# A change to a kernel

A Trainium2 kernel in Tile. Each change is traced through the code before it is run; then its result is given, and at the end why.

## The inputs

From the reference program:

~~~python
D_MODEL = 1024
BATCH = 1
SEQ = 512
DEPTH = 2
GRID_W = 64
CTX_LEN = 256
ROPE_THETA = 10000.0
NORM_EPS = 1e-6
SUBLN_EPS = 1e-5
LN_EPS = 1e-5
Q_BLOCK = 128
A_GROUPS = 8
A_WIDTH = D_MODEL // 2
A_GROUP_DIM = A_WIDTH // A_GROUPS
A_CHUNK = 128
B_HEADS = 4
B_HEAD_DIM = 64
B_V_DIM = 2 * B_HEAD_DIM
B_WIDTH = B_HEADS * B_V_DIM
B_QK = B_HEADS * 2 * B_HEAD_DIM
EVEN_IN = 3 * A_WIDTH + 2 * B_QK + 2 * B_WIDTH
EVEN_MIX = A_WIDTH + B_WIDTH
EVEN_SPLITS = (A_WIDTH, 2 * A_WIDTH, 3 * A_WIDTH, 3 * A_WIDTH + B_QK,
               3 * A_WIDTH + 2 * B_QK, 3 * A_WIDTH + 2 * B_QK + B_WIDTH)
C_HEADS = 8
C_NOPE = 128
C_ROPE = 64
C_V = 128
C_Q_RANK = 256
C_KV_RANK = 128
C_WIDTH = C_HEADS * C_V
ODD_IN = C_Q_RANK + C_KV_RANK + C_ROPE + C_WIDTH
ODD_SPLITS = (C_Q_RANK, C_Q_RANK + C_KV_RANK, C_Q_RANK + C_KV_RANK + C_ROPE)
N_EVEN = (DEPTH + 1) // 2
N_ODD = DEPTH // 2
kernel_name = 'hybrid_gmlp_diffattn_mla_prefix_dit'
F32 = jnp.float32
~~~

The reference program's inputs, by name, type and shape:

~~~text
x: float32 [1, 512, 1024]
c: float32 [1, 1024]
ctx: float32 [1, 256, 1024]
c_ctx: float32 [1024]
norm_w: float32 [2, 1024]
ada_w: float32 [2, 1024, 3072]
ada_b: float32 [2, 3072]
even_w_in: float32 [1, 1024, 3584]
a_ws: float32 [1, 8, 128, 128]
a_bs: float32 [1, 8, 128]
a_ln_w: float32 [1, 512]
a_ln_b: float32 [1, 512]
b_lq1: float32 [1, 64]
b_lk1: float32 [1, 64]
b_lq2: float32 [1, 64]
b_lk2: float32 [1, 64]
b_subln_w: float32 [1, 128]
even_w_out: float32 [1, 1024, 1024]
odd_w_in: float32 [1, 1024, 1472]
c_q_norm_w: float32 [1, 256]
c_wq_b: float32 [1, 256, 1536]
c_kv_norm_w: float32 [1, 128]
c_wkv_b: float32 [1, 128, 2048]
odd_w_out: float32 [1, 1024, 1024]
final_w: float32 [1024]
~~~

## The kernel

This version passes the check below.

~~~python
import math
from contextlib import ExitStack, contextmanager, nullcontext
import numpy as np
import concourse.bass as bass
import concourse.tile as tile
from concourse import mybir
from concourse.masks import make_identity
from concourse._compat import with_exitstack
F32 = mybir.dt.float32
F32R = mybir.dt.float32r
AF = mybir.ActivationFunctionType
ALU = mybir.AluOpType
AX = mybir.AxisListType
PSUM = bass.MemoryType.PSUM
P = 128
D = 1024
NL = 512
NC_ = 256
NT = 768
LAM_INIT = 0.8 - 0.6 * math.exp(-0.3 * 0)
ROT = [i ^ 16 for i in range(32)]
NO_SYNC = mybir.DependencyInfo(mybir.DependencyClass.NoSync, mybir.DependencyReason.DATA)
C_SCALE = 192.0 ** -0.5
@with_exitstack
def tile_backbone(ctx: ExitStack, tc: tile.TileContext, a: dict, out: bass.AP):
    nc = tc.nc
    PE, ACT, DVE, POOL, SP = nc.tensor, nc.scalar, nc.vector, nc.gpsimd, nc.sync
    cst = ctx.enter_context(tc.tile_pool(name="cst", bufs=1))
    wp = ctx.enter_context(tc.tile_pool(name="wp", bufs=3))
    sp = ctx.enter_context(tc.tile_pool(name="sp", bufs=2))
    ps_mm = ctx.enter_context(tc.tile_pool(name="ps_mm", bufs=2, space=PSUM))
    ps_s = ctx.enter_context(tc.tile_pool(name="ps_s", bufs=2, space=PSUM))
    ps_t = ctx.enter_context(tc.tile_pool(name="ps_t", bufs=2, space=PSUM))
    n_ = [0]
    def nm(s):
        n_[0] += 1
        return f"{s}_{n_[0]}"
    def pool(name, side):
        return tc.alloc_tile_pool(name=name, bufs=1, side=side, reuse_waits="tile")
    def til(pl, shape, dt, tag, bufs=1):
        return pl.tile(shape, dt, tag=tag, name=nm(tag), bufs=bufs)
    def mm_ps():
        return ps_mm.tile([P, 512], F32, tag="mm", name=nm("mm"))
    def tr_ps():
        return ps_t.tile([P, 512], F32, tag="tr", name=nm("tr"))
    def small(n=8):
        return sp.tile([P, n], F32, tag=f"s{n}", name=nm("s"), bufs=12 if n == 8 else 2)
    def split(src, h, l, scale=None, eng=None):
        if scale is None:
            ACT.activation(h, src, AF.Copy)
            (eng or DVE).tensor_tensor(l, src, h.bitcast(F32), op=ALU.subtract)
        else:
            ACT.activation(h, src, AF.Copy, scale=scale)
            DVE.scalar_tensor_tensor(l, src, scale, h.bitcast(F32), op0=ALU.mult, op1=ALU.subtract)
    def silu2(dst, src):
        ACT.activation(dst, src, AF.Tanh, scale=0.5)
        DVE.scalar_tensor_tensor(dst, dst, 1.0, src, op0=ALU.add, op1=ALU.mult)
    def mm3(ps, lhs, rhs, first, last):
        (lh, ll), (rh, rl) = lhs, rhs
        PE.matmul(ps, lh, rh, start=first, stop=False)
        PE.matmul(ps, lh, rl, start=False, stop=False)
        PE.matmul(ps, ll, rh, start=False, stop=last)
    @contextmanager
    def in_order(*engines):
        traced = nc.cur_bb.bb.instructions
        n = len(traced)
        yield
        last = {}
        for i in traced[n:]:
            if i.engine in [e.engine for e in engines]:
                if i.engine in last:
                    tc.add_manual_dep(i, last[i.engine], NO_SYNC, reason="in_order")
                last[i.engine] = i.name
    def const(name, shape):
        t = cst.tile(shape, F32, name=name + "_sb")
        SP.dma_start(t, a[name])
        return t
    def fill(pl, tag, n):
        pl.tile([P, n], F32, tag=tag, name=tag)
    fill(cst, "fill0", 96)
    ident = cst.tile([P, P], F32, name="ident")
    cvec = const("cvec", [P, 8, 2])
    fill(cst, "fill1", 64)
    fill(sp, "fill3", 64)
    p_xt = pool("xt", "left")
    p_mix = pool("mix", "left")
    p_bg = pool("bg", "left")
    p_fill = pool("fill", "right")
    fill(p_fill, "fill2", 136)
    p_in = pool("in", "right")
    xq = [til(p_in, [P, 6, 256], F32, "x", 4) for _ in range(4)]
    def load_x(j, t0, n):
        SP.dma_start(xq[j][:, t0:t0 + n, :], a["x"][j][:, t0:t0 + n, :])
    def load_raw(src):
        raw = wp.tile([P, 1024], F32, tag="raw", name=nm("wr"), bufs=2)
        SP.dma_start(raw, src)
        return raw
    def load_ada(n, pl, bufs):
        res = []
        for c in range(4):
            w = til(pl, [P, 2, 512], F32, "ada", bufs)
            SP.dma_start(w, a["ada"][n, c].rearrange("p (k n) -> p k n", k=2))
            res.append(w)
        return res
    for j in range(4):
        load_x(j, 0, 4)
    adab = const("adab", [P, 2, 6, 4])
    normw = const("normw", [P, 2, 8])
    wch = a["ew"]
    w0 = load_raw(wch[0])
    adaw = [load_ada(0, p_in, 12)]
    for j in range(4):
        load_x(j, 4, 2)
    adaw.append(load_ada(1, p_in, 12))
    make_identity(nc, ident)
    ones = cst.tile([P, 1], F32, name="ones")
    DVE.memset(ones, 1.0)
    mhalf = cst.tile([P, 32], F32, name="mhalf")
    DVE.memset(mhalf, -0.5)
    def rsqrt(dst, src, n):
        return POOL.tensor_tensor(dst, src, mhalf[:, :n], op=ALU.pow)
    c32 = til(p_bg, [P, 8, 32], F32, "c32")
    POOL.memset(c32, 0.0)
    ACT.activation(c32[:, :, :2], cvec, AF.Silu)
    AD = cst.tile([P, 2, 6, 4, 2], F32, name="AD")
    gT = cst.tile([P, 2, 8, 2], F32, name="gT")
    adab1 = cst.tile([P, 2, 4, 2], F32, name="adab1")
    def shift_of(li, kt, v):
        return AD[:, li, kt // 2, kt % 2, v:v + 1]
    def ada_chunk(li, j, ws):
        ps = tr_ps()
        for kt in range(8):
            for b in range(4):
                PE.matmul(ps[32 * b:32 * b + 32, :P], c32[:, kt, :], ws[kt // 2][:, kt % 2, b * P:(b + 1) * P],
                          start=kt == 0, stop=kt == 7)
        row = til(p_bg, [P, P], F32, "arow", 2)
        DVE.tensor_copy(row, ps[:, :P])
        ps = tr_ps()
        PE.transpose(ps[:, :P], row, ident)
        r = ps[:, :P].rearrange("p (b v) -> p b v", b=4)[:, :, :2]
        def wide(x):
            n = x.shape[1]
            return x.unsqueeze(2).to_broadcast([P, n, 2])
        if j < 4:
            DVE.tensor_tensor(AD[:, li, j, :2, :], r[:, :2], wide(adab[:, li, j, :2]), op=ALU.add)
            g = gT[:, li, 2 * j:2 * j + 2, :]
            DVE.tensor_tensor(g, r[:, 2:], wide(adab1[:, li, j, :]), op=ALU.add)
            DVE.tensor_tensor(g, g, wide(normw[:, li, 2 * j:2 * j + 2]), op=ALU.mult)
        else:
            DVE.tensor_tensor(AD[:, li, j, :, :], r, wide(adab[:, li, j, :]), op=ALU.add)
    ada_rest = [(0, 4), (0, 5)] + [(1, j) for j in range(6)]
    ada_loaded = []
    def ada_ahead():
        if len(ada_loaded) < 8:
            li, j = ada_rest[len(ada_loaded)]
            ada_loaded.append((li, j, load_ada(6 * li + j, p_a, 7)))
    ada_done = [0]
    def ada_step():
        if ada_done[0] < 8:
            ada_chunk(*ada_loaded[ada_done[0]])
            ada_done[0] += 1
            ada_ahead()
    def gate_rows(g, li, v):
        for j in range(2):
            ps = tr_ps()
            for b in range(4):
                PE.transpose(ps[:, b * P:(b + 1) * P], AD[:, li, 4 + j, b, v:v + 1].to_broadcast([P, P]), ident)
            DVE.tensor_scalar(g[:, j * 512:(j + 1) * 512], ps, 0.5, None, op0=ALU.mult)
    def ssq_quarter(xt, acc, j, t0, n):
        for t in range(t0, t0 + n):
            jk = sp.tile([P, 256], F32, tag="junk", name=nm("junk"))
            ACT.activation(jk, xt[:, t, :], AF.Square, accum_out=acc[:, t * 4 + j:t * 4 + j + 1])
    def rstd_of(acc, t0, n, marks=None):
        s = small(8)
        DVE.tensor_reduce(s[:, :n], acc[:, t0 * 4:(t0 + n) * 4].rearrange("p (t j) -> p t j", j=4), axis=AX.X, op=ALU.add)
        r = small(8)
        m = DVE.tensor_scalar(s[:, :n], s[:, :n], 1.0 / D, 1e-6, op0=ALU.mult, op1=ALU.add)
        p = rsqrt(r[:, :n], s[:, :n], n)
        if marks is not None:
            marks += [m.ins, p.ins]
        return r
    def rows_of(pl, r, n):
        rb = til(pl, [P, n * P], F32, f"rb{n}")
        ps = tr_ps()
        for t in range(n):
            PE.transpose(ps[:, t * P:(t + 1) * P], r[:, t:t + 1].to_broadcast([P, P]), ident)
        DVE.tensor_copy(rb, ps[:, :n * P])
        return rb
    def modulate(pl, li, xt, j, rb, xh, xl, v):
        t0, n = ((0, 4), (4, 2))[v]
        cols = slice(t0 * P, (t0 + n) * P)
        for i in range(2):
            kt = 2 * j + i
            ps = tr_ps()
            for t in range(n):
                PE.transpose(ps[:, t * P:(t + 1) * P], xt[:, t0 + t, i * P:(i + 1) * P], ident)
            m = til(pl, [P, NL], F32, "xm", 2)[:, :n * P]
            DVE.scalar_tensor_tensor(m, ps[:, :n * P], gT[:, li, kt, v:v + 1], rb, op0=ALU.mult, op1=ALU.mult)
            ACT.activation(xh[:, i, cols], m, AF.Identity, bias=shift_of(li, kt, v), scale=1.0)
            DVE.scalar_tensor_tensor(xl[:, i, cols], m, shift_of(li, kt, v), xh[:, i, cols].bitcast(F32),
                                     op0=ALU.add, op1=ALU.subtract)
    def load_w(src, pl=None, nb=0, eng=POOL, tags=("wo", "wo"), after=None):
        raw = load_raw(src)
        with tc.issue_after(after) if after else nullcontext():
            return split_w(raw, pl, nb, eng, tags)
    def split_w(raw, pl=None, nb=0, eng=POOL, tags=("wo", "wo")):
        if pl is None:
            h, l = (wp.tile([P, 1024], F32R, tag="w" + s, name=nm("w" + s)) for s in "hl")
        else:
            h, l = (til(pl, [P, 1024], F32R, t, nb) for t in tags)
        split(raw, h, l, eng=eng)
        return h, l
    def load_w256(srcs, pl=None, nb=0, eng=POOL, after=None):
        return [[x.rearrange("p (k n) -> p k n", k=4) for x in load_w(s, pl, nb, eng, after=after)] for s in srcs]
    def proj_tok(XT, w, pairs, evac):
        for p in pairs:
            ps = mm_ps().rearrange("p (i n) -> p i n", i=2)
            for i in range(2):
                t = 2 * p + i
                for kt in range(8):
                    XH, XL = XT[kt // 2]
                    s = (slice(None), kt % 2, slice(t * P, (t + 1) * P))
                    wh, wl = w[kt // 4]
                    mm3(ps[:, i, :], (XH[s], XL[s]), (wh[:, kt % 4, :], wl[:, kt % 4, :]), kt == 0, kt == 7)
            evac(p, ps)
    def proj_feat(XT, w, spans):
        h, l = (x.rearrange("p (k n) -> p k n", k=8) for x in w)
        res = []
        for t0, n in spans:
            ps = mm_ps()
            for kt in range(8):
                XH, XL = XT[kt // 2]
                s = (slice(None), kt % 2, slice(t0, t0 + n))
                mm3(ps[:, :n], (h[:, kt, :], l[:, kt, :]), (XH[s], XL[s]), kt == 0, kt == 7)
            res.append(ps[:, :n])
        return res
    SPANS = ((0, NL), (NL, NC_))
    def rope(pl, raw, dst):
        sh = til(pl, [P, NL], F32, "sh")
        DVE.stream_shuffle(sh, raw, ROT)
        POOL.tensor_tensor(dst, raw, cos, op=ALU.mult)
        POOL.tensor_tensor(sh, sh, sin, op=ALU.mult)
        DVE.tensor_tensor(dst, dst, sh, op=ALU.add)
    def half(r0):
        return slice(r0, r0 + 64)
    def stack_q(pl, q, n):
        qs = til(pl, [P, 2, n], F32R, "qs", 2)
        for m in range(2):
            a_, b_ = half(64 * m), half(64 - 64 * m)
            ACT.activation(qs[a_, m, :], q[a_, :n], AF.Copy)
            DVE.tensor_tensor(qs[b_, m, :], q[a_, :n], qs[a_, m, :].bitcast(F32), op=ALU.subtract)
        return qs
    def softmax_exp(S, e, sm, col, K):
        nmx = small(8)
        v = S if K == NT else S[:, :1, :]
        w = 384 if K == NT else 256
        DVE.tensor_reduce(nmx[:, :1], v[:, :, :w], axis=AX.XY, op=ALU.max, negate=True)
        ACT.activation(e.rearrange("p (c k) -> p c k", k=w), v[:, :, :w], AF.Exp, bias=nmx[:, :1],
                       scale=1.0, accum_out=sm[:, col:col + 1])
    def s_chunks(K):
        return ((0, 0, 384), (1, 384, 384)) if K == NT else ((0, NL, 256),)
    acc = small(24)
    def ssq_vector(j, t):
        jk = til(p_in, [P, 256], F32, "jk", 2)
        DVE.scalar_tensor_tensor(jk, xq[j][:, t, :], 1.0, xq[j][:, t, :], op0=ALU.mult, op1=ALU.mult,
                                 accum_out=acc[:, t * 4 + j:t * 4 + j + 1])
    for j in range(4):
        ssq_quarter(xq[j], acc, j, 0, 2)
        for t in range(2, 4):
            ssq_vector(j, t)
    marks = []
    rs = [rstd_of(acc, 0, 4, marks)]
    POOL.tensor_scalar(adab1, adab[:, :, :4, 2:], 1.0, None, op0=ALU.add)
    with tc.issue_after(marks[1]):
        ws_in = [split_w(w0)]
    def normalise(j, v):
        t0, n = ((0, 4), (4, 2))[v]
        for t in range(n):
            x_ = xq[j][:, t0 + t, :]
            ACT.activation(x_, x_, AF.Copy, scale=rs[v][:, t:t + 1])
    def modulate_in(j, v, i, xh, xl):
        t0, n = ((0, 4), (4, 2))[v]
        cols = slice(t0 * P, (t0 + n) * P)
        kt = 2 * j + i
        ps = tr_ps()[:, :n * P]
        for t in range(n):
            PE.transpose(ps[:, t * P:(t + 1) * P], xq[j][:, t0 + t, i * P:(i + 1) * P], ident)
        m = til(p_in, [P, NL], F32, "xm", 2)[:, :n * P]
        g = gT[:, 0, kt, v:v + 1]
        h = ACT.activation(xh[:, i, cols], ps, AF.Identity, bias=shift_of(0, kt, v), scale=g)
        if v == 0:
            DVE.tensor_scalar(m, ps, g, shift_of(0, kt, v), op0=ALU.mult, op1=ALU.add)
        else:
            ACT.activation(m, ps, AF.Identity, bias=shift_of(0, kt, v), scale=g)
        DVE.tensor_tensor(xl[:, i, cols], m, xh[:, i, cols].bitcast(F32), op=ALU.subtract)
        return h
    avb = [mm_ps() for _ in range(2)]
    for _ in range(2):
        S = ps_s.tile([P, 2, 512], F32, tag="S", name=nm("S"))
        avb += [S[:, c, :] for c in range(2)]
    XT = [tuple(til(p_xt, [P, 2, NT], F32R, f"x{s}{j}") for s in "hl") for j in range(4)]
    def adapt(j):
        ada_chunk(0, j, adaw[j])
        for v in range(2):
            for i in range(2):
                modulate_in(j, v, i, *XT[j])
    def av_part(j, w, ts):
        xh, xl = XT[j]
        wh, wl = w
        for t in ts:
            for i in range(2):
                s = (slice(None), i, slice(t * P, (t + 1) * P))
                mm3(avb[t], (xh[s], xl[s]), (wh[:, i, :], wl[:, i, :]), j == 0 and i == 0, j == 3 and i == 1)
    normalise(0, 0)
    ada_chunk(0, 0, adaw[0])
    for i in range(2):
        modulate_in(0, 0, i, *XT[0])
    for q in range(4):
        ssq_quarter(xq[q], acc, q, 4, 1)
        ssq_vector(q, 5)
    rs.append(rstd_of(acc, 4, 2))
    normalise(0, 1)
    for i in range(2):
        modulate_in(0, 1, i, *XT[0])
    for j in range(4):
        if j < 3:
            for v in range(2):
                normalise(j + 1, v)
        w = [x.rearrange("p (k n) -> p k n", k=2) for x in ws_in[j]]
        av_part(j, w, range(4))
        if j < 3:
            ws_in.append(load_w(wch[j + 1]))
            if j < 2:
                adaw.append(load_ada(j + 2, p_in, 12))
            adapt(j + 1)
        av_part(j, w, range(4, 6))
    p_in.release()
    p_a = pool("pa", "right")
    cos = const("cos", [P, NL])
    sin = const("sin", [P, NL])
    absT = const("absT", [P, 8])
    subw = const("subw", [P, 1])
    lnwb = til(p_a, [P, 2, 512], F32, "lnwb")
    SP.dma_start(lnwb, a["lnwb"])
    DVE.tensor_scalar(subw, subw, 1.0 - LAM_INIT, None, op0=ALU.mult)
    gav = [til(p_a, [P, 512], F32, "gav", 6) for _ in range(6)]
    for t in range(6):
        ACT.activation(gav[t], avb[t], AF.Gelu)
    vnh, vnl = (til(p_a, [P, 6, 512], F32R, "vn" + s) for s in "hl")
    mv = til(p_a, [P, 64, 2], F32, "mv")[:, :6, :]
    for t in range(6):
        st = small(8)
        DVE.bn_stats(st[:, :6], gav[t])
        DVE.bn_aggr(mv[:, t, :], st[:, :6])
    lrs = small(8)
    lva = small(8)
    DVE.tensor_scalar(lva[:, :6], mv[:, :, 1], 1e-5, None, op0=ALU.add)
    rsqrt(lrs[:, :6], lva[:, :6], 6)
    for t in range(6):
        v = gav[t]
        DVE.tensor_scalar(v, v, mv[:, t, 0:1], lrs[:, t:t + 1], op0=ALU.subtract, op1=ALU.mult)
        DVE.tensor_tensor(v, v, lnwb[:, 0, :], op=ALU.mult)
        DVE.tensor_tensor(v, v, lnwb[:, 1, :], op=ALU.add)
        split(v, vnh[:, t, :], vnl[:, t, :])
    ada_ahead()
    ada_ahead()
    au = [til(p_mix, [P, 6, 256], F32, "au", 2) for _ in range(2)]
    for b in range(2):
        def ev(p, ps, b=b):
            ACT.activation(au[b][:, 2 * p:2 * p + 2, :], ps, AF.Gelu)
            ada_step()
        proj_tok(XT, load_w256(wch[4 + 2 * b:6 + 2 * b], *((p_a, 8) if b else ())), range(3), ev)
    wsh, wsl = (x.rearrange("p (g n) -> p g n", g=8) for x in load_w(a["wsT"], p_a, 8))
    for g in range(8):
        ps = mm_ps()
        o = ps[:, :384].rearrange("p (t n) -> p t n", t=6)
        s = (slice(None), slice(None), slice(g * 64, (g + 1) * 64))
        mm3(o, (wsh[:, g, :], wsl[:, g, :]), (vnh[s], vnl[s]), True, True)
        u = au[g // 4][:, :, (g % 4) * 64:(g % 4 + 1) * 64]
        DVE.scalar_tensor_tensor(u, o, absT[:, g:g + 1], u,
                                 op0=ALU.add, op1=ALU.mult)
    for b in range(2):
        def ev(p, ps, b=b):
            z = sp.tile([P, 2, 256], F32, tag="z", name=nm("z"))
            ACT.activation(z, ps, AF.Silu)
            ada_step()
            POOL.tensor_tensor(au[b][:, 2 * p:2 * p + 2, :], au[b][:, 2 * p:2 * p + 2, :], z, op=ALU.mult)
        proj_tok(XT, load_w256(wch[8 + 2 * b:10 + 2 * b], p_a, 8), range(3), ev)
    p_a.release()
    p_b = pool("pb", "right")
    nlam = cst.tile([P, 1], F32, name="nlam")
    lqk = sp.tile([P, 4, 64], F32, tag="junk", name="lqk")
    SP.dma_start(lqk, a["lqk"])
    lpr = sp.tile([P, 2, 64], F32, tag="junk", name="lpr")
    DVE.tensor_tensor(lpr, lqk[:, 0::2, :], lqk[:, 1::2, :], op=ALU.mult)
    lsum = small(8)
    DVE.tensor_reduce(lsum[:, :2], lpr, axis=AX.X, op=ALU.add)
    ob = []
    late = []
    KL = til(p_b, [P, 2, NT], F32R, "kl")
    fill(p_b, "fill4", 16)
    for m in range(2):
        POOL.memset(KL[half(64 - 64 * m), m, :].bitcast(F32), 0.0)
    def diff_head(h, V):
        qr = til(p_b, [P, NT], F32, "qr", 2)
        raw = til(sp, [P, NL], F32, "z", 2)
        pl, pc = proj_feat(XT, load_w(wch[16 + 2 * h]), SPANS)
        evac = ACT.activation(raw, pl, AF.Copy, scale=0.125)
        if h == 0:
            with tc.issue_after(evac.ins):
                ACT.activation(lsum[:, 2:4], lsum[:, :2], AF.Exp)
            DVE.tensor_tensor(nlam, lsum[:, 3:4], lsum[:, 2:3], op=ALU.subtract)
            DVE.tensor_scalar(nlam, nlam, -LAM_INIT, None, op0=ALU.add)
        ACT.activation(qr[:, NL:], pc, AF.Copy, scale=0.125)
        rope(p_b, raw, qr[:, :NL])
        QS = stack_q(p_b, qr, NT)
        if h == 0:
            fill(p_b, "fill5", 112)
        kr = til(p_b, [P, NT], F32, "qr", 2)
        raw = til(sp, [P, NL], F32, "z", 2)
        pl, pc = proj_feat(XT, load_w(wch[17 + 2 * h]), SPANS)
        ACT.activation(raw, pl, AF.Copy)
        ACT.activation(kr[:, NL:], pc, AF.Copy)
        rope(p_b, raw, kr[:, :NL])
        KS = til(p_b, [P, 2, NT], F32R, "ks", 2)
        for m in range(2):
            a_, b_ = half(64 * m), half(64 - 64 * m)
            ACT.activation(KS[a_, m, :], kr[a_, :], AF.Copy)
            ACT.activation(KS[b_, m, :], kr[a_, :], AF.Copy)
            DVE.tensor_tensor(KL[a_, m, :], kr[a_, :], KS[a_, m, :].bitcast(F32), op=ALU.subtract)
        if late:
            late.pop()()
        sums = small(8)
        for pair in range(3):
            K = NT if pair < 2 else NC_
            kts = list(range(6)) if pair < 2 else [4, 5]
            es = []
            for i in range(2):
                qt = 2 * pair + i
                e0, e1 = (til(p_b, [P, K], F32, "e", 6) for _ in range(2))
                sm = small(8)
                qs = slice(qt * P, (qt + 1) * P)
                for m in range(2):
                    S = ps_s.tile([P, 2, 512], F32, tag="S", name=nm("S"))
                    for c, k0, n in s_chunks(K):
                        PE.matmul(S[:, c, :n], QS[:, m, qs], KS[:, m, k0:k0 + n], start=True, stop=False)
                    for c, k0, n in s_chunks(K):
                        PE.matmul(S[:, c, :n], QS[:, m, qs], KL[:, m, k0:k0 + n], start=False, stop=True)
                    softmax_exp(S, (e0, e1)[m], *((sm, 0) if m else (sums, qt)), K)
                w1 = small(8)
                DVE.reciprocal(w1[:, 0:1], sm[:, 0:1])
                DVE.scalar_tensor_tensor(w1[:, 1:2], sums[:, qt:qt + 1], nlam, w1[:, 0:1], op0=ALU.mult, op1=ALU.mult)
                DVE.scalar_tensor_tensor(e0, e1, w1[:, 1:2], e0, op0=ALU.mult, op1=ALU.add)
                es.append(e0)
            ah, al = [], []
            for j in range(len(kts) // 2):
                ps = tr_ps()
                for i in range(2):
                    for q in range(2):
                        PE.transpose(ps[:, i * 256 + q * P:i * 256 + (q + 1) * P],
                                     es[q][:, (2 * j + i) * P:(2 * j + i + 1) * P], ident)
                pv = ps.rearrange("p (i n) -> p i n", i=2)
                ah.append(til(p_b, [P, 2, 256], F32R, "ah", 3))
                al.append(til(p_b, [P, 2, 256], F32R, "al", 3))
                split(pv, ah[j], al[j])
            ps = tr_ps()
            for j, kt in enumerate(kts):
                s = (slice(None), kt, slice((h % 2) * P, (h % 2 + 1) * P))
                mm3(ps[:, :256], (V[0][s], V[1][s]), (ah[j // 2][:, j % 2, :], al[j // 2][:, j % 2, :]), j == 0, j == len(kts) - 1)
            ACT.activation(ob[h // 2][:, h % 2, pair * 256:(pair + 1) * 256], ps[:, :256], AF.Copy)
        o = ob[h // 2][:, h % 2, :]
        sq = til(p_b, [P, NT], F32, "e", 6)
        ACT.activation(sq, o, AF.Square)
        ps = tr_ps()
        for t in range(6):
            PE.matmul(ps[:, t:t + 1], sq[:, t * P:(t + 1) * P], ones, start=True, stop=True)
        r = small(8)
        rq = small(8)
        DVE.scalar_tensor_tensor(rq[:, :6], sums[:, :6], 1e-5, sums[:, :6], op0=ALU.mult, op1=ALU.mult)
        DVE.scalar_tensor_tensor(r[:, :6], ps[:, :6], 1.0 / 128, rq[:, :6], op0=ALU.mult, op1=ALU.add)
        rsqrt(r[:, :6], r[:, :6], 6)
        def scale_rows():
            for t0, n in ((0, 4), (4, 2)):
                ps = tr_ps()
                for t in range(n):
                    PE.transpose(ps[:, t * P:(t + 1) * P], r[:, t0 + t:t0 + t + 1].to_broadcast([P, P]), ident)
                s = slice(t0 * P, (t0 + n) * P)
                DVE.scalar_tensor_tensor(o[:, s], o[:, s], subw, ps[:, :n * P], op0=ALU.mult, op1=ALU.mult)
        late.append(scale_rows)
    for hp in range(2):
        V = tuple(til(p_b, [P, 6, 256], F32R, "v", 4) for _ in range(2))
        def ev(p, ps, V=V):
            split(ps, V[0][:, 2 * p:2 * p + 2, :], V[1][:, 2 * p:2 * p + 2, :])
        proj_tok(XT, load_w256(wch[12 + 2 * hp:14 + 2 * hp]), range(3), ev)
        ob.append(til(p_mix, [P, 2, NT], F32, "ob", 2))
        for h in (2 * hp, 2 * hp + 1):
            diff_head(h, V)
    p_b.release()
    p_res = pool("res", "right")
    p_mt = pool("mt", "right")
    MT = [None] * 4
    xres = []
    for b in range(2):
        MT[b] = tuple(til(p_mt, [P, 2, NT], F32R, "mt", 8) for _ in range(2))
        for i in range(2):
            for t0, n in ((0, 4), (4, 2)):
                ps = tr_ps()
                for t in range(n):
                    PE.transpose(ps[:, t * P:(t + 1) * P], au[b][:, t0 + t, i * P:(i + 1) * P], ident)
                s = slice(t0 * P, (t0 + n) * P)
                split(ps[:, :n * P], MT[b][0][:, i, s], MT[b][1][:, i, s], scale=2.0)
    late.pop()()
    gate0 = [til(p_mt, [P, D], F32, "gate", 2) for _ in range(2)]
    for v in range(2):
        gate_rows(gate0[v], 0, v)
    for hp in range(2):
        MT[2 + hp] = tuple(til(p_mt, [P, 2, NT], F32R, "mt", 8) for _ in range(2))
        for i in range(2):
            h = 2 * hp + i
            o = ob[hp][:, i, :]
            for (t0, n), ps in zip(SPANS, proj_feat(XT, load_w(wch[24 + h]), SPANS)):
                z = sp.tile([P, 512], F32, tag="z", name=nm("z"))
                silu2(z[:, :n], ps)
                s = slice(t0, t0 + n)
                DVE.tensor_tensor(o[:, s], o[:, s], z[:, :n], op=ALU.mult)
                split(o[:, s], MT[2 + hp][0][:, i, s], MT[2 + hp][1][:, i, s])
    fill(p_mt, "fill6", 16)
    for j in range(4):
        t = til(p_res, [P, 6, 256], F32, "xr", 4)
        SP.dma_start(t, a["x"][j])
        xres.append(t)
    acc = small(24)
    p_bg.release()
    p_mix.release()
    p_xt.release()
    p_wo = pool("wo", "right")
    def even_out(j, w, pairs):
        def ev(p, ps):
            y = sp.tile([P, 2, 256], F32, tag="z", name=nm("y"))
            g = gate0[p // 2][:, j * 256:(j + 1) * 256].unsqueeze(1).to_broadcast([P, 2, 256])
            DVE.tensor_tensor(y, ps, g, op=ALU.mult)
            x_ = xres[j][:, 2 * p:2 * p + 2, :]
            DVE.tensor_tensor(x_, x_, y, op=ALU.add)
            ssq_quarter(xres[j], acc, j, 2 * p, 2)
        proj_tok(MT, w, pairs, ev)
    for j in range(2):
        even_out(j, load_w256(a["ewo"][2 * j:2 * j + 2], eng=DVE), range(3))
    wo = [load_w256(a["ewo"][2 * j:2 * j + 2], p_wo, 8, DVE) for j in (2, 3)]
    fill(p_wo, "fill7", 48)
    for j in (2, 3):
        even_out(j, wo[j - 2], range(2))
    p_xt = pool("xt1", "left")
    p_n = pool("n1", "left")
    XT = [tuple(til(p_xt, [P, 2, NT], F32R, f"x{s}{j}") for s in "hl") for j in range(4)]
    wod = []
    for c in range(4):
        raw = wp.tile([P, 2, 448], F32, tag="raw", name=nm("wr"), bufs=2)
        SP.dma_start(raw, a["owa"][c].rearrange("p (k n) -> p k n", n=448))
        h, l = (wp.tile([P, 2, 448], F32R, tag="w" + s, name=nm("w" + s)) for s in "hl")
        split(raw, h, l, eng=POOL)
        wod.append((h, l))
    def low_rank(v, kts):
        t0, n, c0 = ((0, 4, 0), (4, 2, 192))[v]
        for kt in kts:
            XH, XL = XT[kt // 2]
            wh, wl = wod[kt // 2]
            for t in range(n):
                s = (slice(None), kt % 2, slice((t0 + t) * P, (t0 + t + 1) * P))
                mm3(banks[t0 + t][:, c0:448], (XH[s], XL[s]), (wh[:, kt % 2, c0:], wl[:, kt % 2, c0:]), kt == 0, kt == 7)
    r = rstd_of(acc, 0, 4)
    even_out(2, wo[0], range(2, 3))
    rb = rows_of(p_n, r, 4)
    for j in range(4):
        if j == 2:
            even_out(3, wo[1], range(2, 3))
        modulate(p_n, 1, xres[j], j, rb, *XT[j], 0)
    S = [ps_s.tile([P, 2, 512], F32, tag="S", name=nm("S")) for _ in range(2)]
    banks = [s_[:, c, :] for s_ in S for c in range(2)]
    r = rstd_of(acc, 4, 2)
    low_rank(0, range(0, 4))
    rb = rows_of(p_n, r, 2)
    for j in range(4):
        modulate(p_n, 1, xres[j], j, rb, *XT[j], 1)
    banks += [mm_ps(), mm_ps()]
    low_rank(0, range(4, 6))
    low_rank(1, range(0, 6))
    for v in (1, 0):
        low_rank(v, range(6, 8))
    p_n.release()
    p_wo.release()
    p_mt.release()
    p_ol = pool("ol", "right")
    p_r = pool("r1", "left")
    cqw = const("cqw", [P, 2])
    ckw = const("ckw", [P, 1])
    cr = til(p_r, [P, 6, 448], F32, "cr")
    krt = til(p_r, [P, NT], F32, "krt")
    Vp = tuple(til(p_ol, [P, 6, P], F32R, f"vp{s}") for s in "hl")
    Kp = tuple(til(p_ol, [P, NT], F32R, f"kp{s}") for s in "hl")
    KR = tuple(til(p_ol, [P, NT], F32R, f"kr{s}") for s in "hl")
    fill(p_ol, "fill8", 16)
    CQ = [tuple(til(p_ol, [P, NL], F32R, f"cq{s}{i}") for s in "hl") for i in range(2)]
    def rows_done(v):
        t0, n, c0 = ((0, 4, 0), (4, 2, 192))[v]
        cq, ckv, kr = cr[:, :, :256], cr[:, :, 256:384], cr[:, :, 384:448]
        st = small(8)
        for t in range(n):
            jk = sp.tile([P, 256], F32, tag="junk", name=nm("junk"))
            ACT.activation(jk[:, :P], ckv[:, t0 + t, :], AF.Square, accum_out=st[:, t:t + 1])
            if c0 == 0:
                jk = sp.tile([P, 256], F32, tag="junk", name=nm("junk"))
                if t < 2:
                    ACT.activation(jk, cq[:, t, :], AF.Square, accum_out=st[:, n + t:n + t + 1])
                else:
                    DVE.scalar_tensor_tensor(jk, cq[:, t, :], 1.0, cq[:, t, :], op0=ALU.mult, op1=ALU.mult,
                                             accum_out=st[:, n + t:n + t + 1])
        m = 2 * n if c0 == 0 else n
        DVE.tensor_scalar(st[:, :n], st[:, :n], 1.0 / 128, 1e-6, op0=ALU.mult, op1=ALU.add)
        if c0 == 0:
            DVE.tensor_scalar(st[:, n:m], st[:, n:m], 1.0 / 256, 1e-6, op0=ALU.mult, op1=ALU.add)
        rsqrt(st[:, :m], st[:, :m], m)
        yield
        if c0 == 0:
            for t in range(n):
                DVE.tensor_scalar(cq[:, t, :], cq[:, t, :], st[:, n + t:n + t + 1], C_SCALE, op0=ALU.mult, op1=ALU.mult)
            for i in range(2):
                ps = tr_ps()
                for t in range(4):
                    PE.transpose(ps[:, t * P:(t + 1) * P], cq[:, t, i * P:(i + 1) * P], ident)
                split(ps, CQ[i][0], CQ[i][1], scale=cqw[:, i:i + 1])
        for t in range(n):
            DVE.tensor_scalar(ckv[:, t0 + t, :], ckv[:, t0 + t, :], st[:, t:t + 1], None, op0=ALU.mult)
        yield
        split(ckv[:, t0:t0 + n, :], Vp[0][:, t0:t0 + n, :], Vp[1][:, t0:t0 + n, :])
        s = slice(t0 * P, (t0 + n) * P)
        ps = tr_ps()
        for t in range(n):
            PE.transpose(ps[:, t * P:(t + 1) * P], ckv[:, t0 + t, :], ident)
        split(ps[:, :n * P], Kp[0][:, s], Kp[1][:, s], scale=ckw)
        ps = tr_ps()
        for t in range(n):
            PE.transpose(ps[:64, t * P:(t + 1) * P], kr[:, t0 + t, :], ident)
        ACT.activation(krt[:64, s], ps[:64, :n * P], AF.Copy)
        DVE.tensor_copy(krt[64:, s], ps[:64, :n * P])
        if c0 == 0:
            krr = til(p_r, [P, NL], F32, "krr")
            rope(p_r, krt[:, s], krr)
            split(krr, KR[0][:, s], KR[1][:, s])
        else:
            split(krt[:, s], KR[0][:, s], KR[1][:, s])
    zT = []
    def gate_steps(hs):
        for h in hs:
            if h % 2 == 0:
                zT.append(til(p_ol, [P, 2, NL], F32, "zT", 4))
            tags = (("qs", "qs"), ("qn", "qn"))
            w = load_w(a["owz"][h], p_ol, 2, eng=DVE, tags=tags[h]) if h < 2 else load_w(a["owz"][h], eng=DVE)
            wh, wl = (x.rearrange("p (k n) -> p k n", k=8) for x in w)
            ps = mm_ps()
            for kt in range(8):
                XH, XL = XT[kt // 2]
                s = (slice(None), kt % 2, slice(0, NL))
                mm3(ps, (wh[:, kt, :], wl[:, kt, :]), (XH[s], XL[s]), kt == 0, kt == 7)
                if kt == 7:
                    silu2(zT[h // 2][:, h % 2, :], ps)
                yield
    def head_gates(hs):
        for _ in gate_steps(hs):
            pass
    def steps(g, n):
        for _ in range(n):
            next(g, None)
    def load_qk():
        wqT = [til(p_ol, [P, 4, 256], F32, "zT", 4) for _ in range(2)]
        for i in range(2):
            SP.dma_start(wqT[i], a["wqT"][i].rearrange("p (h n) -> p h n", h=4))
        wkT = til(p_ol, [P, 8, P], F32, "zT", 4)
        SP.dma_start(wkT, a["wkT"].rearrange("p (h n) -> p h n", h=8))
        return wqT, wkT
    for t in (4, 5, 0, 1, 2, 3):
        cut = 256 if t > 3 else 0
        DVE.tensor_copy(cr[:, t, cut:], banks[t][:, cut:448])
    rows = [rows_done(v) for v in range(2)]
    gates = gate_steps(range(2))
    with in_order(PE):
        next(rows[0])
        next(rows[1])
        steps(gates, 11)
        next(rows[0])
        qk = load_qk()
        steps(gates, 2)
        next(rows[0], None)
        steps(gates, 2)
        next(rows[1])
        next(rows[1], None)
        steps(gates, 16)
    wqT, wkT = qk
    fill(p_ol, "fill9", 112)
    WQ = []
    for i in range(2):
        WQ.append(tuple(til(p_ol, [P, 8, P], F32R, f"wqk{s}{i}") for s in "hl"))
        S = ps_s.tile([P, 2, 512], F32, tag="S", name=nm("S"))
        for hq in range(2):
            ps = S[:, hq, :]
            for k in range(4):
                h = 4 * hq + k
                PE.matmul(ps[:, k * P:(k + 1) * P], wqT[h // 4][:, h % 4, i * P:(i + 1) * P], wkT[:, h, :],
                          start=True, stop=True)
            pv = ps.rearrange("p (k n) -> p k n", k=4)
            split(pv, WQ[i][0][:, 4 * hq:4 * hq + 4, :], WQ[i][1][:, 4 * hq:4 * hq + 4, :])
    p_r.release()
    head_gates(range(2, 6))
    wv = tuple(x.rearrange("p (h n) -> p h n", h=8) for x in load_w(a["wv"], eng=DVE))
    wqr = tuple(x.rearrange("p (k n) -> p k n", k=2) for x in load_w(a["wqr"], eng=DVE))
    def rope_queries(hp):
        ps = mm_ps()
        for i in range(2):
            s = (slice(None), i, slice(hp * P, (hp + 1) * P))
            mm3(ps, (wqr[0][s], wqr[1][s]), CQ[i], i == 0, i == 1)
        raw = til(sp, [P, NL], F32, "z", 2)
        ACT.activation(raw, ps, AF.Copy)
        qrt = til(p_ol, [P, NL], F32, "qr")
        rope(p_ol, raw, qrt)
        return stack_q(p_ol, qrt, NL)
    def latent_queries(h):
        ps = mm_ps()
        for i in range(2):
            mm3(ps, (WQ[i][0][:, h, :], WQ[i][1][:, h, :]), CQ[i], i == 0, i == 1)
        QN = til(p_ol, [P, 2, NL], F32R, "qn", 2)
        split(ps, QN[:, 0, :], QN[:, 1, :])
        return QN
    QRs = [rope_queries(0)]
    QNs = [latent_queries(0)]
    head_gates((6, 7))
    p_xt.release()
    p_mc = pool("mc", "left")
    p_c2 = pool("pc2", "left")
    MC = [tuple(til(p_mc, [P, 2, NL], F32R, "mc", 8) for _ in range(2)) for _ in range(4)]
    def score_step(h, pair, q):
        m = h % 2
        QR, QN = QRs[h // 2], QNs[h]
        qs = slice((2 * pair + q) * P, (2 * pair + q + 1) * P)
        S = ps_s.tile([P, 2, 512], F32, tag="S", name=nm("S"))
        for c, k0, n in s_chunks(NT):
            ks = slice(k0, k0 + n)
            o = S[:, c, :n]
            PE.matmul(o, QR[:, m, qs], KR[0][:, ks], start=True, stop=False)
            mm3(o, (QN[:, 0, qs], QN[:, 1, qs]), (Kp[0][:, ks], Kp[1][:, ks]), False, False)
        for c, k0, n in s_chunks(NT):
            ks = slice(k0, k0 + n)
            PE.matmul(S[:, c, :n], QR[:, m, qs], KR[1][:, ks], start=False, stop=True)
        e = til(p_c2, [P, NT], F32, "e", 4)
        if h + pair + q == 0:
            fill(p_c2, "fill10", 96)
        sm = small(8)
        softmax_exp(S, e, sm, 0, NT)
        r = small(8)
        DVE.reciprocal(r[:, :1], sm[:, :1])
        late_c.append(ACT.activation(e, e, AF.Copy, scale=r[:, :1]).ins)
        return e
    def value_steps(h, pair, es, osp):
        ah, al = [], []
        for j in range(3):
            ps = tr_ps()
            for i in range(2):
                for q in range(2):
                    PE.transpose(ps[:, i * 256 + q * P:i * 256 + (q + 1) * P],
                                 es[q][:, (2 * j + i) * P:(2 * j + i + 1) * P], ident)
            pv = ps.rearrange("p (i n) -> p i n", i=2)
            ah.append(til(p_c2, [P, 2, 256], F32R, "ah", 5))
            al.append(til(p_c2, [P, 2, 256], F32R, "al", 5))
            split(pv, ah[j], al[j])
            yield
        ps = mm_ps()
        for kt in range(6):
            mm3(ps[:, :256], (Vp[0][:, kt, :], Vp[1][:, kt, :]), (ah[kt // 2][:, kt % 2, :], al[kt // 2][:, kt % 2, :]), kt == 0, kt == 5)
        s = slice(pair * 256, (pair + 1) * 256)
        split(ps[:, :256], osp[:, 0, s], osp[:, 1, s], scale=ckw)
        yield
    def head_out(h, osp):
        ps = mm_ps()
        mm3(ps, (wv[0][:, h, :], wv[1][:, h, :]), (osp[:, 0, :], osp[:, 1, :]), True, True)
        y = sp.tile([P, 512], F32, tag="z", name=nm("y"))
        DVE.tensor_tensor(y, ps, zT[h // 2][:, h % 2, :], op=ALU.mult)
        split(y, MC[h // 2][0][:, h % 2, :NL], MC[h // 2][1][:, h % 2, :NL])
    late_c = []
    steps_, osps, es = {}, {}, {}
    for n in range(18):
        h, pair = divmod(n, 2)
        if n < 16:
            if pair == 0:
                osps[h] = til(p_c2, [P, 2, NL], F32R, "op", 2)
            es[n] = [score_step(h, pair, 0)]
        if 1 <= n < 17:
            steps_[n - 1] = value_steps((n - 1) // 2, (n - 1) % 2, es[n - 1], osps[(n - 1) // 2])
            steps(steps_[n - 1], 2)
        if n < 16:
            es[n].append(score_step(h, pair, 1))
        if n > 1:
            steps(steps_[n - 2], 1)
        if 1 <= n < 17:
            steps(steps_[n - 1], 1)
        if n < 16:
            if pair == 0 and h < 7:
                QNs.append(latent_queries(h + 1))
            if pair == 1 and h % 2 == 0 and h < 6:
                QRs.append(rope_queries(h // 2 + 1))
            if n == 12:
                owo0 = load_w256(a["owo"][0:2], after=late_c[-1])
        if n > 2 and n % 2 == 1:
            head_out((n - 3) // 2, osps[(n - 3) // 2])
    p_c2.release()
    p_ol.release()
    p_wo = pool("wo1", "right")
    gate1, finw = (til(p_wo, [P, D], F32, "gate", 2) for _ in range(2))
    gate_rows(gate1, 1, 0)
    SP.dma_start(finw, a["finw"])
    acc = small(24)
    yt = [til(p_wo, [P, D], F32, "yt", 4) for _ in range(4)]
    def odd_out(j, w, ts):
        c = slice(j * 256, (j + 1) * 256)
        for t in ts:
            ps = mm_ps()[:, :256]
            for h in range(8):
                MH, ML = MC[h // 2]
                s = (slice(None), h % 2, slice(t * P, (t + 1) * P))
                wh, wl = w[h // 4]
                mm3(ps, (MH[s], ML[s]), (wh[:, h % 4, :], wl[:, h % 4, :]), h == 0, h == 7)
            x_ = xres[j][:, t, :]
            y = sp.tile([P, 256], F32, tag="z", name=nm("y"))
            DVE.tensor_tensor(y, ps, gate1[:, c], op=ALU.mult)
            DVE.tensor_tensor(x_, x_, y, op=ALU.add)
            jk = sp.tile([P, 256], F32, tag="junk", name=nm("junk"))
            ACT.activation(jk, x_, AF.Square, accum_out=acc[:, t * 4 + j:t * 4 + j + 1])
            (POOL if j < 2 else DVE).tensor_tensor(yt[t][:, c], x_, finw[:, c], op=ALU.mult)
    odd_out(0, owo0, range(4))
    wo = [load_w256(a["owo"][2 * j:2 * j + 2], p_wo, 12, DVE) for j in range(1, 4)]
    fill(p_wo, "fill11", 32)
    odd_out(1, wo[0], range(4))
    for t in range(4):
        for j in (2, 3):
            odd_out(j, wo[j - 1], (t,))
        rs = rstd_of(acc, t, 1)
        DVE.tensor_scalar(yt[t][:, :640], yt[t][:, :640], rs[:, :1], None, op0=ALU.mult)
        ACT.activation(yt[t][:, 640:], yt[t][:, 640:], AF.Copy, scale=rs[:, :1])
        SP.dma_start(out[t * P:(t + 1) * P, :], yt[t])
    p_wo.release()
    p_mc.release()
    p_res.release()
    p_fill.release()
def _rope_tables():
    inv = np.float32(10000.0) ** (-np.arange(0, 32, 2, dtype=np.float32) / np.float32(32))
    tok = np.arange(NL)
    ang_r = (tok // 64).astype(np.float32)[:, None] * inv[None, :]
    ang_c = (tok % 64).astype(np.float32)[:, None] * inv[None, :]
    ang = np.concatenate([ang_r, ang_r, ang_c, ang_c], axis=-1)
    sign = np.where((np.arange(64) % 32) < 16, -1.0, 1.0).astype(np.float32)
    cos, sin = np.cos(ang).astype(np.float32), np.sin(ang).astype(np.float32) * sign
    return np.ascontiguousarray(np.tile(cos.T, (2, 1))), np.ascontiguousarray(np.tile(sin.T, (2, 1)))
def _chunks(w, cols, nk):
    K, N = w.shape
    v = w.reshape(K // (P * nk), nk, P, N // cols, cols)
    return v.transpose(3, 0, 2, 1, 4).reshape(-1, P, nk * cols)
def _layout(i):
    A = {k: np.asarray(v) for k, v in i.items()}
    r = {}
    x = np.concatenate([A["x"][0], A["ctx"][0]], 0)
    r["x"] = x.reshape(6, P, 4, 256).transpose(2, 1, 0, 3)
    c = np.stack([A["c"][0], A["c_ctx"]], 0)
    r["cvec"] = c.reshape(2, 8, P).transpose(2, 1, 0)
    r["normw"] = A["norm_w"].reshape(2, 8, P).transpose(2, 0, 1)
    ada, adab = [], []
    for li in range(2):
        W = A["ada_w"][li].T
        for j in range(6):
            if j < 4:
                rows = np.r_[j * 256:(j + 1) * 256, D + j * 256:D + (j + 1) * 256]
            else:
                rows = np.arange(2 * D + (j - 4) * 512, 2 * D + (j - 3) * 512)
            ada.append(W[rows].reshape(4, P, D))
            adab.append(A["ada_b"][li][rows])
    r["ada"] = np.stack([w.reshape(512, 4, 2, P).transpose(1, 3, 2, 0).reshape(4, P, 1024) for w in ada])
    r["adab"] = np.stack(adab).reshape(2, 6, 4, P).transpose(3, 0, 1, 2)
    r["cos"], r["sin"] = _rope_tables()
    r["absT"] = A["a_bs"][0].T
    r["subw"] = A["b_subln_w"][0][:, None]
    lqk = np.stack([A["b_lq1"][0], A["b_lk1"][0], A["b_lq2"][0], A["b_lk2"][0]])
    r["lqk"] = np.broadcast_to(lqk, (P, 4, 64))
    r["lnwb"] = np.broadcast_to(np.stack([A["a_ln_w"][0], A["a_ln_b"][0]]), (P, 2, 512))
    w = A["even_w_in"][0]
    au, av, az = w[:, :512], w[:, 512:1024], w[:, 1024:1536]
    bq, bk, bv, bz = w[:, 1536:2048], w[:, 2048:2560], w[:, 2560:3072], w[:, 3072:]
    qk = np.stack([_chunks(bq, 128, 8), _chunks(bk, 128, 8)], 1).reshape(8, P, 1024)
    r["ew"] = np.concatenate([_chunks(av, 512, 2), _chunks(au, 256, 4), _chunks(az, 256, 4), _chunks(bv, 256, 4),
                              qk, _chunks(bz, 128, 8)])
    r["wsT"] = A["a_ws"][0].transpose(2, 0, 1).reshape(P, 1024)
    r["ewo"] = _chunks(A["even_w_out"][0], 256, 4)
    o = A["odd_w_in"][0]
    owa = o[:, :448].reshape(8, P, 448).transpose(1, 0, 2)
    r["owa"] = owa.reshape(P, 4, 896).transpose(1, 0, 2)
    r["owz"] = _chunks(o[:, 448:], 128, 8)
    wq = A["c_wq_b"][0].reshape(256, 8, 192)
    r["wqT"] = wq[:, :, :128].transpose(2, 1, 0).reshape(P, 2, 1024).transpose(1, 0, 2)
    r["wqr"] = wq[:, :, 128:].reshape(2, P, 512).transpose(1, 0, 2).reshape(P, 1024)
    wkv = A["c_wkv_b"][0].reshape(128, 8, 256)
    r["wkT"] = wkv[:, :, :128].transpose(2, 1, 0).reshape(P, 1024)
    r["wv"] = wkv[:, :, 128:].reshape(P, 1024)
    r["cqw"] = A["c_q_norm_w"][0].reshape(2, P).T
    r["ckw"] = A["c_kv_norm_w"][0][:, None]
    r["owo"] = _chunks(A["odd_w_out"][0], 256, 4)
    r["finw"] = np.broadcast_to(A["final_w"], (P, D))
    return {k: np.ascontiguousarray(v, dtype=np.float32) for k, v in r.items()}
def kernel(**inputs):
    import concourse.bacc as bacc
    from concourse.bass_utils import run_bass_kernel_spmd
    arrays = _layout(inputs)
    nc = bacc.Bacc("TRN2", target_bir_lowering=False, num_devices=1, dynamic_dma_scratch_size=1024)
    aps = {k: nc.dram_tensor("in_" + k, v.shape, F32, kind="ExternalInput").ap() for k, v in arrays.items()}
    out = nc.dram_tensor("out_dram", (NL, D), F32, kind="ExternalOutput").ap()
    with tile.TileContext(nc) as tc:
        tile_backbone(tc, aps, out)
    r = run_bass_kernel_spmd(nc, [{"in_" + k: v for k, v in arrays.items()}], core_ids=[0])
    return np.asarray(r.results[0]["out_dram"]).reshape(1, NL, D)
~~~

## The check

Each version is built for the chip and then run in the instruction-level simulator with its race detector on. The run must end, and the outputs must be finite and agree with the reference within bounds. A version can fail by a data race, a semaphore race, a deadlock, NaN or inf, wrong values, a read of memory that it has not written, or a refusal by the build. The simulator fills memory that was never written with NaN and refuses most reads of bytes that still belong to an earlier tile. Tile gives a tile its slot at its first write; tiles of one tag take their slots in the order in which the code first writes them, while other ready work may be reordered; a deadlock over slots is found when the kernel is built. The race detector takes semaphore waits and drains, with what follows from them, as order. Queue order serves between TensorE's matmuls and transposes, except in the row-tile case below; on another engine it does not order a compute instruction's write after an earlier compute instruction's read, whatever the distance. It also counts as data races, when nothing orders them, two engines on one PSUM bank and 32-partition quadrant, reads included; two matmuls from different row tiles of one tiling mode into one bank and quadrant; and two Pool instructions in which different Q7 cores both read or both write the same 16 partitions, the cores being counted from each operand's start partition. A wait on an engine's compute instruction covers its earlier compute instructions. Most reads of SBUF or PSUM bytes last written under another tensor's name are refused, padding included.

## Change 1, to the kernel above

~~~diff
--- before.py
+++ after.py
@@ -81,7 +81,7 @@
     ident = cst.tile([P, P], F32, name="ident")
     cvec = const("cvec", [P, 8, 2])
     fill(cst, "fill1", 64)
-    fill(sp, "fill3", 64)
+    fill(sp, "fill3", 52)
     p_xt = pool("xt", "left")
     p_mix = pool("mix", "left")
     p_bg = pool("bg", "left")
@@ -127,7 +127,18 @@
     adab1 = cst.tile([P, 2, 4, 2], F32, name="adab1")
     def shift_of(li, kt, v):
         return AD[:, li, kt // 2, kt % 2, v:v + 1]
-    def ada_chunk(li, j, ws):
+    def wide(x, nv=2):
+        return x.unsqueeze(2).to_broadcast([P, x.shape[1], nv])
+    def ada_bias(li, j, r):
+        nv = r.shape[2]
+        if j < 4:
+            DVE.tensor_tensor(AD[:, li, j, :2, :], r[:, :2], wide(adab[:, li, j, :2]), op=ALU.add)
+            g = gT[:, li, 2 * j:2 * j + 2, :]
+            DVE.tensor_tensor(g, r[:, 2:], wide(adab1[:, li, j, :]), op=ALU.add)
+            DVE.tensor_tensor(g, g, wide(normw[:, li, 2 * j:2 * j + 2]), op=ALU.mult)
+        else:
+            DVE.tensor_tensor(AD[:, li, j, :, :nv], r, wide(adab[:, li, j, :], nv), op=ALU.add)
+    def ada_chunk(j, ws):
         ps = tr_ps()
         for kt in range(8):
             for b in range(4):
@@ -137,29 +148,46 @@
         DVE.tensor_copy(row, ps[:, :P])
         ps = tr_ps()
         PE.transpose(ps[:, :P], row, ident)
-        r = ps[:, :P].rearrange("p (b v) -> p b v", b=4)[:, :, :2]
-        def wide(x):
-            n = x.shape[1]
-            return x.unsqueeze(2).to_broadcast([P, n, 2])
-        if j < 4:
-            DVE.tensor_tensor(AD[:, li, j, :2, :], r[:, :2], wide(adab[:, li, j, :2]), op=ALU.add)
-            g = gT[:, li, 2 * j:2 * j + 2, :]
-            DVE.tensor_tensor(g, r[:, 2:], wide(adab1[:, li, j, :]), op=ALU.add)
-            DVE.tensor_tensor(g, g, wide(normw[:, li, 2 * j:2 * j + 2]), op=ALU.mult)
-        else:
-            DVE.tensor_tensor(AD[:, li, j, :, :], r, wide(adab[:, li, j, :]), op=ALU.add)
-    ada_rest = [(0, 4), (0, 5)] + [(1, j) for j in range(6)]
+        ada_bias(0, j, ps[:, :P].rearrange("p (b v) -> p b v", b=4)[:, :, :2])
+    csb = til(p_bg, [P, 2, D], F32, "csb")
+    def lay_csb():
+        for c in range(2):
+            for v in range(2):
+                ps = tr_ps()
+                for k in range(4):
+                    PE.transpose(ps[:, k * P:(k + 1) * P], c32[:, 4 * c + k, v:v + 1].to_broadcast([P, P]), ident)
+                o = csb[:, v, c * 512:(c + 1) * 512]
+                if v:
+                    DVE.tensor_copy(o, ps)
+                else:
+                    ACT.activation(o, ps, AF.Copy)
+    ada_rest = [(li, j, b) for li, j in [(0, 4), (0, 5)] + [(1, j) for j in range(6)] for b in range(4)]
     ada_loaded = []
-    def ada_ahead():
-        if len(ada_loaded) < 8:
-            li, j = ada_rest[len(ada_loaded)]
-            ada_loaded.append((li, j, load_ada(6 * li + j, p_a, 7)))
-    ada_done = [0]
-    def ada_step():
-        if ada_done[0] < 8:
-            ada_chunk(*ada_loaded[ada_done[0]])
+    ada_done = [0, None]
+    def ada_ahead(n):
+        for _ in range(n):
+            k = len(ada_loaded)
+            if k < len(ada_rest):
+                w = til(p_a, [P, D], F32, "ada", 4)
+                SP.dma_start(w, a["adr"][k])
+                ada_loaded.append(w)
+    def ada_steps(n):
+        for _ in range(n):
+            k = ada_done[0]
+            if k == len(ada_rest):
+                return
+            li, j, b = ada_rest[k]
+            nv = 1 if (li, j // 4) == (1, 1) else 2
+            if b == 0:
+                ada_done[1] = sp.tile([P, 4, nv], F32, tag=f"ar{nv}", name=nm("ar"), bufs=2)
+            r, w = ada_done[1], ada_loaded[k]
+            for v in range(nv):
+                jk = w if v == nv - 1 else til(p_a, [P, D], F32, "ajk")
+                DVE.scalar_tensor_tensor(jk, w, 1.0, csb[:, v, :], op0=ALU.mult, op1=ALU.mult, accum_out=r[:, b, v:v + 1])
+            if b == 3:
+                ada_bias(li, j, r)
             ada_done[0] += 1
-            ada_ahead()
+            ada_ahead(1)
     def gate_rows(g, li, v):
         for j in range(2):
             ps = tr_ps()
@@ -300,7 +328,7 @@
         avb += [S[:, c, :] for c in range(2)]
     XT = [tuple(til(p_xt, [P, 2, NT], F32R, f"x{s}{j}") for s in "hl") for j in range(4)]
     def adapt(j):
-        ada_chunk(0, j, adaw[j])
+        ada_chunk(j, adaw[j])
         for v in range(2):
             for i in range(2):
                 modulate_in(j, v, i, *XT[j])
@@ -312,7 +340,8 @@
                 s = (slice(None), i, slice(t * P, (t + 1) * P))
                 mm3(avb[t], (xh[s], xl[s]), (wh[:, i, :], wl[:, i, :]), j == 0 and i == 0, j == 3 and i == 1)
     normalise(0, 0)
-    ada_chunk(0, 0, adaw[0])
+    lay_csb()
+    ada_chunk(0, adaw[0])
     for i in range(2):
         modulate_in(0, 0, i, *XT[0])
     for q in range(4):
@@ -362,14 +391,15 @@
         DVE.tensor_tensor(v, v, lnwb[:, 0, :], op=ALU.mult)
         DVE.tensor_tensor(v, v, lnwb[:, 1, :], op=ALU.add)
         split(v, vnh[:, t, :], vnl[:, t, :])
-    ada_ahead()
-    ada_ahead()
     au = [til(p_mix, [P, 6, 256], F32, "au", 2) for _ in range(2)]
     for b in range(2):
         def ev(p, ps, b=b):
             ACT.activation(au[b][:, 2 * p:2 * p + 2, :], ps, AF.Gelu)
-            ada_step()
-        proj_tok(XT, load_w256(wch[4 + 2 * b:6 + 2 * b], *((p_a, 8) if b else ())), range(3), ev)
+            ada_steps(2 if b or p == 2 else 0)
+        w = load_w256(wch[4 + 2 * b:6 + 2 * b], *((p_a, 8) if b else ()))
+        if b == 0:
+            ada_ahead(4)
+        proj_tok(XT, w, range(3), ev)
     wsh, wsl = (x.rearrange("p (g n) -> p g n", g=8) for x in load_w(a["wsT"], p_a, 8))
     for g in range(8):
         ps = mm_ps()
@@ -383,9 +413,10 @@
         def ev(p, ps, b=b):
             z = sp.tile([P, 2, 256], F32, tag="z", name=nm("z"))
             ACT.activation(z, ps, AF.Silu)
-            ada_step()
+            ada_steps(4)
             POOL.tensor_tensor(au[b][:, 2 * p:2 * p + 2, :], au[b][:, 2 * p:2 * p + 2, :], z, op=ALU.mult)
-        proj_tok(XT, load_w256(wch[8 + 2 * b:10 + 2 * b], p_a, 8), range(3), ev)
+        proj_tok(XT, load_w256(wch[8 + 2 * b:10 + 2 * b], p_a, 8, DVE), range(3), ev)
+    assert ada_done[0] == len(ada_rest)
     p_a.release()
     p_b = pool("pb", "right")
     nlam = cst.tile([P, 1], F32, name="nlam")
@@ -879,7 +910,8 @@
                 rows = np.arange(2 * D + (j - 4) * 512, 2 * D + (j - 3) * 512)
             ada.append(W[rows].reshape(4, P, D))
             adab.append(A["ada_b"][li][rows])
-    r["ada"] = np.stack([w.reshape(512, 4, 2, P).transpose(1, 3, 2, 0).reshape(4, P, 1024) for w in ada])
+    r["ada"] = np.stack([w.reshape(512, 4, 2, P).transpose(1, 3, 2, 0).reshape(4, P, 1024) for w in ada[:4]])
+    r["adr"] = np.concatenate(ada[4:])
     r["adab"] = np.stack(adab).reshape(2, 6, 4, P).transpose(3, 0, 1, 2)
     r["cos"], r["sin"] = _rope_tables()
     r["absT"] = A["a_bs"][0].T
~~~

### Trace

1. The hunks in order.
   - `fill3` goes from 64 to 52 columns in `sp`.
   - `wide` and `ada_bias` are hoisted; `ada_bias` takes `nv` from `r.shape[2]`.
   - `ada_chunk` loses `li` and calls `ada_bias(0, j, ...)`.
   - New `csb` [P,2,1024] in `p_bg`, filled by `lay_csb` through `tr` banks.
   - `ada_rest` becomes 32 (li, j, b) entries; `ada` in `p_a` becomes 4 slots, with new tags `ajk`, `ar2`, `ar1`.
   - `lay_csb()` comes before the first `ada_chunk`; the `ev` callbacks call `ada_steps`; the z weights split on DVE; an assert is added.
   - `_layout`: `ada` keeps 4 blocks, the rest become `adr`.

2. Host layout. `ada` gets one [4,128,1024] array per (li, j) in the order (0,0)..(0,5),(1,0)..(1,5). `np.concatenate(ada[4:])` gives 8×4 = 32 blocks [128,1024], beginning (0,4) b=0..3, then (0,5), then (1,0). `ada_rest` iterates in that order with b innermost, so k=0 is (0,4,0), k=8 is (1,0,0), k=31 is (1,5,3). `load_ada` is now called only with n = 0, 1 and `j + 2` = 2, 3, so `ada[:4]` covers it. `kernel` builds a DRAM tensor for each key, so `a["adr"][k]` is [128,1024], the shape of `w`.

3. Arithmetic. `W = ada_w[li].T`, so partition p of block b is output row b*128+p and the free axis is the contraction index. `lay_csb` transposes `c32[:, 4 * c + k, v:v + 1].to_broadcast([P, P])`: every output row holds column (4c+k, v) of `c32`, laid at column c*512 + k*128 + j. `cvec` is laid [p, kt, v] with index kt*128+p, so `csb[p, v, i]` is silu(c_v)[i] on each partition. The product summed along the row is the wanted dot, in FP32. In the matmul path, output row b*128+p was likewise found at [p, b, v] after the transpose. The values match.

4. Loop counts. In the au loop, b=0 runs 0, 0, 2 steps at p=0, 1, 2; b=1 runs 2, 2, 2. That is 8. The z loop runs 4×3×2 = 24. The total is 32, so `assert ada_done[0] == len(ada_rest)` holds. Four tiles are loaded by `ada_ahead(4)` before the first step, and each step adds one: at step k, min(k+4, 32) are loaded. Step 0 finds index 0, step 16 finds 20 loaded, step 31 finds 32. No list index overruns. `p_a` is bound before the first call.

5. Do four `ada` slots deadlock? Load k+4 takes the slot of tile k. Its last accessor is step k's second `scalar_tensor_tensor` (or its only one when nv=1), which precedes the load in code and needs only `w`, `csb`, `ajk` and `r`. None of these depends on a later load. SP also carries raw weight loads behind it, but step k needs no raw weight. `ar2` and `ar1` turn over only after the `ada_bias` of the earlier group. No cycle forms.

6. DVE instruction legality. `DVE.scalar_tensor_tensor(jk, w, 1.0, csb[:, v, :], ..., accum_out=r[:, b, v:v + 1])` has two FP32 SBUF inputs starting at partition 0, an immediate, and an accumulator output, the form `ssq_vector` uses. Both inputs begin in one quadrant, so the Trainium skill's hang condition for two SBUF inputs is not met. On the last v, `jk = w`: output and in0 are the identical pattern. Can the in-place write spoil later reads? The skill's overlap warning concerns a partially overlapping output under the two-port modes; with a second tensor operand such modes are unavailable, and here each element replaces itself after it is read.

7. v=1 writes `w`, which v=0 read on the same engine. The DVE queue does not by itself order a write after an earlier read. Both accesses go through tile `w`, so Tile records the WAR dependency and emits the wait. The same holds for `ajk`, rewritten each step and read by nobody, and for the accumulator columns that `ada_bias` reads.

8. Unwritten bytes. For (1,4) and (1,5), nv = 1, so `AD[:, 1, 4:6, :, 1]` is never written. Who reads it? `shift_of` uses kt//2 ≤ 3. `gate_rows(gate1, 1, 0)` reads v=0 only. `gate_rows(gate0[v], 0, v)` reads li=0, where (0, 4//4) is (0,1), hence nv=2. For (1,0..3), j//4 = 0, hence nv=2, and both v are needed by `modulate`. Every `r[:, b, v]` with v < nv is filled before b==3 triggers the read. `csb` halves c=0,1 for v=0,1 cover all 2048 columns.

9. Shapes in `ada_bias`. With nv=1: `AD[:, li, j, :, :1]` is [P,4,1], `r` is [P,4,1], `wide(..., 1)` is [P,4,1]. With j<4: `r[:, :2]` is [P,2,2] against `wide` [P,2,2]; `gT` slice [P,2,2]. All agree. `adab1` and `normw` are written long before.

10. PSUM in `lay_csb`. Each of the four `tr_ps()` tiles is one 2 KiB bank (512 FP32), four transposes on disjoint columns. Evacuation is by ACT (v=0) or DVE (v=1), each of its own tile, and live tiles do not share a bank. Tile orders the copy after the transposes and the slot's reuse after the copy. `ident` and `c32` exist by then. Transposes do not accumulate with one another, so the cleared bits do no harm.

11. Space. `csb` adds 8192 bytes to `p_bg`, live through `p_a` and `p_b`. `p_a` before: 4096+12288+24576+512+32768+28672 = 102912; after, with `ada` 16384 and `ajk` 4096, 94720. Left: 75776 before, 49152+24576+10240 = 83968 after. Sum in the `p_a` phase: 178688 both times. `p_b`: 6144+64+6144+2048+12288+448+12288+18432+6144+6144+24576 = 94720, with 83968 again 178688. So the peak equals the one the earlier version already fitted.

12. `sp`: `fill3` gives back 2×48 = 96 bytes; `ar2` takes 2×32 and `ar1` 2×16, also 96. If tiles round to 32 bytes, growth is 64 bytes. The full sum is about 6464 (`cst`) + 32768 (`wp`) + 7264 (`sp`) + 544 (`fill2`) + 178688 = 225728, against 229376 less a 1024-byte scratch setting, 228352. It fits.

13. z weights split on DVE. `split(..., eng=DVE)` writes `l = src - h`, after ACT wrote h. `wo` order: au b=1 takes 4 slots, `wsT` 2, z0 4, z1 4, over 8 slots; z0 waits for two au1 tiles, z1 for the other two and `wsT`, all consumed earlier in code. No new cycle. POOL keeps its `au * z` multiply with the same operands.

14. Weighing. No fault was found. The riskiest new access is the in-place write of `w` in the last dot product together with its slot's reload; the Tile dependency on `w` and the load placed after the step (`ada_ahead(1)` last) close it. Next is the partly written `AD`, closed by `gate_rows(gate1, 1, 0)`. Space stays at the former peak. The forecast is that the version passes.

Verdict before the run: it passes the check (chance of passing: 91 in 100).

### Result

The version passed the check.

## Why change 1 passed

A near version produced NaN or inf:

~~~text
NonfiniteError: tr_1346_7198 has 65536 nan elements, 100%
~~~

From that version to this one:

~~~diff
--- before.py
+++ after.py
@@ -396,5 +396,5 @@
         def ev(p, ps, b=b):
             ACT.activation(au[b][:, 2 * p:2 * p + 2, :], ps, AF.Gelu)
-            ada_steps(2 * b)
+            ada_steps(2 if b or p == 2 else 0)
         w = load_w256(wch[4 + 2 * b:6 + 2 * b], *((p_a, 8) if b else ()))
         if b == 0:
@@ -417,4 +417,5 @@
             POOL.tensor_tensor(au[b][:, 2 * p:2 * p + 2, :], au[b][:, 2 * p:2 * p + 2, :], z, op=ALU.mult)
         proj_tok(XT, load_w256(wch[8 + 2 * b:10 + 2 * b], p_a, 8, DVE), range(3), ev)
+    assert ada_done[0] == len(ada_rest)
     p_a.release()
     p_b = pool("pb", "right")
~~~

The easiest place to break was the step count. `ada_rest` holds 8 × 4 = 32 entries and `ada_steps` calls `ada_bias` only at `b == 3`, so if the last step is missed, a whole (li, j) group of `AD` is never written. `ada_steps(2 if b or p == 2 else 0)` gives 0, 0, 2 for b=0 and 2, 2, 2 for b=1: 8 steps. The z loop's `ada_steps(4)` adds 24, making 32.

The near version's `ada_steps(2 * b)` gives 0 for b=0 and 6 for b=1, so 30 in all. Entries k=30 and k=31, (1,5,2) and (1,5,3), are never done, and `AD[:, 1, 5]` stays unwritten. `gate_rows(gate1, 1, 0)` then transposes `AD[:, li, 4 + j, b, v:v + 1]` at j=1 into one `tr` tile of 128 × 512 = 65536 elements. All are NaN, as the message counts; that this is the tile it names is likely, since the message gives only `tr_1346_7198`.

`assert ada_done[0] == len(ada_rest)` would have stopped the near version while tracing (not run). In the kernel before the change, 12 `ada_step()` calls served 8 chunks, so none was missed. The deciding rule, that the simulator fills memory that was never written with NaN, is the check's; the count comes from the code.

The trace in hindsight. The forecast was right. Step 4 decided it: 8 + 24 = 32 steps against 32 entries. Step 8 named the reader of the last group, `gate_rows(gate1, 1, 0)`, and step 9 closed the shapes.

Step 12 is false in one figure, "7264 (sp)". Recounted after the change, `sp` is 4096 + 2048 + 384 + 192 + 416 + 64 + 32 = 7232 bytes, or 7296 with each tile rounded to 32 bytes. The rounded total is 225760, not "225728", and still fits under 228352.

Step 11's 178688 is the largest sum only of the phases that the change touches, not the kernel's peak. With `p_c2` live, `p_res`, `p_ol`, `p_mc` and `p_c2` hold 24576 + 80384 + 32768 + 41344 = 179072 bytes, before the change and after it, so the largest rounded total is 226144, which fits too.

Step 7's "rewritten each step" is too wide: `ajk` is written only in the 24 steps with `nv` = 2, since with `nv` = 1 the only product goes into `w`. Nothing in the forecast rests on it.

The pass settles the doubts over slots, space and the in-place write of `w` for this check; it settles nothing about a chip.

To carry over. When work is cut into finer steps that are spread over loop callbacks, add up the steps that the callbacks give and compare the sum with the list's length, since a short count leaves the last group unwritten until a much later read.
